# A change to a kernel

A Trainium2 kernel in raw Bass. Each change is traced through the code before it is run; then its result is given, and at the end why.

## The inputs

From the reference program:

~~~python
D_MODEL = 1024
BATCH = 1
SEQ = 1024
DEPTH = 1
DEC_BATCH = 8
DEC_SEQ = 8
PAST_LEN = 8192
PAGE_SIZE = 128
D_PLE = 256
A_HEADS = 8
A_HEAD_DIM = 64
A_WIDTH = A_HEADS * A_HEAD_DIM
DECAY_LORA = 64
AAA_LORA = 64
GATE_LORA = 128
GN_EPS_RWKV = 64e-5
B_HEADS = 4
B_QK_DIM = 64
B_V_DIM = 128
B_QK_WIDTH = B_HEADS * B_QK_DIM
B_WIDTH = B_HEADS * B_V_DIM
RET_CHUNK = 128
ROPE_BASE = 10000.0
GN_EPS = 1e-5
MIX_WIDTH = A_WIDTH + B_WIDTH
SHIFT_WIDTH = 3 * A_WIDTH + DECAY_LORA + AAA_LORA + GATE_LORA
IN_WIDTH = SHIFT_WIDTH + 2 * B_QK_WIDTH + 2 * B_WIDTH
N_GROUPS = 4
EXPERTS_PER_GROUP = 4
N_EXPERTS = N_GROUPS * EXPERTS_PER_GROUP
D_EXPERT = 256
TOP_K_INNER = 2
DEEPNORM_ALPHA = (2 * DEPTH) ** 0.25
DEEPNORM_BETA = (8 * DEPTH) ** -0.25
LN_EPS = 1e-5
kernel_name = "hybrid_rwkv7_retention_hmoe_step"
~~~

The reference program's inputs, by name, type and shape:

~~~text
x_prompt: float32 [1, 1024, 1024]
x_sample: float32 [8, 8, 1024]
p_prompt: float32 [1, 1, 1024, 256]
p_sample: float32 [1, 8, 8, 256]
state_wkv: float32 [1, 8, 8, 64, 64]
state_shift: float32 [1, 8, 1024]
state_ret: float32 [1, 8, 4, 64, 128]
w_in: float32 [1, 1024, 3328]
mu_shift: float32 [1, 1792]
w_decay_up: float32 [1, 64, 512]
decay_base: float32 [1, 512]
w_aaa_up: float32 [1, 64, 512]
aaa_base: float32 [1, 512]
w_gate_up: float32 [1, 128, 512]
k_k: float32 [1, 512]
k_a: float32 [1, 512]
r_k: float32 [1, 8, 64]
lnx_g: float32 [1, 8, 64]
lnx_b: float32 [1, 8, 64]
ret_gn_g: float32 [1, 4, 128]
ret_gn_b: float32 [1, 4, 128]
w_out: float32 [1, 1024, 1024]
ln1_g: float32 [1, 1024]
ln1_b: float32 [1, 1024]
router_coarse_w: float32 [1, 1024, 4]
router_coarse_b: float32 [1, 4]
router_fine_w: float32 [1, 1024, 16]
router_fine_b: float32 [1, 16]
expert_w1: float32 [1, 16, 1024, 256]
expert_w3: float32 [1, 16, 1024, 256]
expert_w2: float32 [1, 16, 256, 1024]
ln2_g: float32 [1, 1024]
ln2_b: float32 [1, 1024]
w_ple: float32 [1, 256, 1024]
w_ple_gate: float32 [1, 1024, 1024]
ple_norm_g: float32 [1, 1024]
~~~

## The kernel

This version passes the check below. Parts that the changes do not touch are left out, as marked.

~~~python
from contextlib import ExitStack
import numpy as np
import concourse.bass as bass
from concourse import mybir
F32 = mybir.dt.float32
F16 = mybir.dt.float16
U32 = mybir.dt.uint32
I32 = mybir.dt.int32
ALU = mybir.AluOpType
ACT = mybir.ActivationFunctionType
AX = mybir.AxisListType.X
P = 128
D = 1024
KD = D // P
# ... lines 15 to 18 left out
HA, NA = 8, 64
WA = HA * NA
HB, NK, NV = 4, 64, 128
SHIFT_W = 3 * WA + 64 + 64 + 128
# ... lines 23 to 30 left out
NT = SEQ // P
# ... lines 32 to 40 left out
LEVELS = 7
# ... lines 42 to 56 left out
VEC = ["decay_base", "aaa_base", "k_k", "k_a", "r_k", "lnx_g", "lnx_b", "ret_gn_g", "ret_gn_b"]
VEC_OFF = dict(zip(VEC, range(0, WA * 9, WA)))
VEC_N = WA * 9
# ... lines 60 to 141 left out
        self.sem = ctx.enter_context(nc.semaphore(name)) if ctx is not None else nc.alloc_semaphore(name)
# ... lines 143 to 146 left out
    def at(self, t, j=None):
        return (t * self.per + (self.per if j is None else j) + (1 if self.primed else 0)) * self.by
# ... lines 149 to 152 left out
def project(nc, soft, arena, x_all, w_mixed, w_plain, mu, proj, wx, ws, load_next):
# ... lines 154 to 156 left out
    kp = KD // pieces
    half = NSLICE // 4
    assert per % nb == 0 and nb % 2 == 0 and TILES // 2 >= pieces and NSLICE == 8 and MIXED == 4
    with ExitStack() as ctx:
# ... lines 161 to 194 left out
        with nc.Block() as block:
# ... lines 196 to 232 left out
            def _(pe):
                def two_slices(i, mixed):
                    width, s0 = wide[mixed], 0 if mixed else MIXED
                    for q in range(per):
# ... lines 237 to 246 left out
                        for k in range(KD):
                            if m == 0 and k % kp == 0:
                                pe.wait_ge(w_lo, (s0 + 2 * i + u) * pieces + k // kp + 1)
# ... lines 250 to 282 left out
            def _(act):
# ... lines 284 to 286 left out
                def split_w(s, c):
                    u, r, mixed = s % 2, slice(kp * c, kp * c + kp), s < MIXED
# ... lines 289 to 316 left out
            def _(dve):
# ... lines 318 to 320 left out
                def split_w(s, c):
                    dve.wait_ge(w_hi, s * pieces + c + 1)
                    u, r, mixed = s % 2, slice(kp * c, kp * c + kp), s < MIXED
# ... lines 324 to 354 left out
class Arena:
    PARTS = (("sh", SHIFT_W), ("curB", IN_W - SHIFT_W), ("fc", FC_N), ("bt", WA), ("kt", WA), ("gate", WA), ("kh", HB * NK),
             ("wlo", WA), ("wga", WA), ("mc", MC_N), ("mtu", HA * HALF), ("rest", HALF + P // 8))
    def __init__(self, nc, ctx):
        self.all = ctx.enter_context(nc.sbuf_tensor("arena", [P, sum(w for _, w in self.PARTS)], F32))
        at = 0
# ... lines 361 to 386 left out
def mixer(nc, const, arena, proj, fconst, s0T_d, r0_d, yT_d, wkv_p, ret_p, wkv_s, ret_s, w_out, wo_in, wx, ws, sorted_h):
    signals = []
    with ExitStack() as ctx:
# ... lines 390 to 403 left out
        sh = with_arena("sh", SHIFT_W)
        curB = with_arena("curB", IN_W - SHIFT_W)
        loraT = sb("loraT", [P, 2 * P])
        lw = sb("lw", [P, WA])
        ga = sb("ga", [P, WA])
        gate = with_arena("gate", WA)
        kk = sb("kk", [P, WA])
        kp = sb("kp", [P, WA])
        t1 = sb("t1", [P, WA])
        t3 = sb("t3", [P, WA])
        e1 = sb("e1", [P, WA])
        e2 = sb("e2", [P, WA])
        e3 = sb("e3", [P, WA])
# ... lines 417 to 419 left out
        bt = with_arena("bt", WA)
        kt = with_arena("kt", WA)
        bonus = two("bonus", [P, HA])
# ... lines 423 to 435 left out
        L, M, MT, X = ([z[:, 4 * g:4 * g + 4] for g in range(2)] for z in (L_all, M_all, MT_all, X_all))
        MTu = [z.rearrange("p (h t) -> p h t", h=HA) for z in (sb("mtu", [P, HA * HALF]), arena.part["mtu"])]
        spread = sb("spread", [TS, 3, WA])
# ... lines 439 to 441 left out
        S = sb("S", [P, HA // 2, NA])
        S0 = sb("S0", [P, HA // 2, 2, NA])
        R = sb("R", [P, HB // 2, 2, NV])
        t2 = sb("t2", [P, WA])
        y = sb("y", [P, HA + HB * 2, NA])
        sq = sb("sq", [P, WA])
        sg = sb("sg", [P, WA])
# ... lines 449 to 452 left out
        rv_spread = [past[0:TS, 512 * n:512 * n + 512] for n in range(3)] + [z[0:TS] for z in (kk, kp, t3, ga, e3)]
# ... lines 454 to 462 left out
        def v(name, width=WA):
            return vec[:, VEC_OFF[name]:VEC_OFF[name] + width]
        eye_c = mcs[:, MC_EYE:MC_EYE + HALF]
        def heads(x, n):
            return x.rearrange("p (h d) -> p h d", h=n)
# ... lines 468 to 479 left out
        bonus_d = sig("bonus_d", 3)
# ... lines 481 to 554 left out
        def later(t, n):
            return not isinstance(t, int) or t >= n
        @block.sync
        def _(sp):
            def load(t, u, k, sample=False):
                if later(t, 2):
# ... lines 561 to 563 left out
                if sample:
                    rows = proj[SAMPLE0:SAMPLE0 + DB * (DS + 1)].rearrange("(b t) c -> b t c", b=DB)
                    sp.dma_start(sh[u][0:TS, :], rows[:, 1:, 0:SHIFT_W]).then_inc(rwkv_in[u].sem, 16)
                    sp.dma_start(past[0:TS, :], rows[:, :DS, IN_W:]).then_inc(rwkv_in[u].sem, 16)
                    sp.dma_start(curB[u][0:TS, :], rows[:, 1:, SHIFT_W:IN_W]).then_inc(ret_in[u].sem, 16)
                else:
                    own = proj[1:1 + SEQ].rearrange("(n p) c -> n p c", p=P)[t]
                    sp.dma_start(sh[u][:], own[:, 0:SHIFT_W]).then_inc(rwkv_in[u].sem, 16)
# ... lines 572 to 587 left out
            load(NT, 0, NT // 2, sample=True)
# ... lines 589 to 612 left out
        def _(pe):
            mm = nc.tensor.matmul
            def f_loraT(t, u):
                pe.wait_ge(lora_d.sem, lora_d.at(t))
                pe.wait_ge(exp_a.sem, exp_a.at(t, 0))
                if later(t, 1):
                    pe.wait_ge(sc_d.sem, sc_d.at(t - 1))
                    pe.wait_ge(loff_a.sem, loff_a.at(t - 1))
                if later(t, 2):
                    pe.wait_ge(yT_a.sem, yT_a.at(t - 3))
                nc.tensor.transpose(B[0][:, 0:P], sh[u][:, 3 * WA:3 * WA + P], ident[:])
                nc.tensor.transpose(B[0][:, P:2 * P], sh[u][:, 3 * WA + P:3 * WA + 2 * P], ident[:]).then_inc(loraT_p.sem, 1)
# ... lines 625 to 641 left out
            def turn(t, u):
                srcs = [(e2, scaled_d, 4), (bt[u], scaled_d, 1), (e1, scaled_d, 3), (kt[u], scaled_d, 2)]
                for n, (src, s, j) in enumerate(srcs):
                    pe.wait_ge(s.sem, s.at(t, j))
                    if n >= 2:
                        pe.wait_ge(turn_a.sem, turn_a.at(t, n - 1))
                    for q in range(4):
                        m = nc.tensor.transpose(B[2 + n % 2][:, q * P:(q + 1) * P], src[:, q * P:(q + 1) * P], ident[:])
                    m.then_inc(turn_p.sem, 1)
                    if n == 2:
                        lower(t)
                pe.wait_ge(rot_d.sem, rot_d.at(t))
                pe.wait_ge(turn_a.sem, turn_a.at(t, 3))
                for q in range(4):
                    src = rot[:, q * P:(q + 1) * P] if q < 2 else qh[:, (q - 2) * P:(q - 1) * P]
                    m = nc.tensor.transpose(B[2][:, q * P:(q + 1) * P], src, ident[:])
                m.then_inc(turn_p.sem, 1)
                pe.wait_ge(turn_a.sem, turn_a.at(t, 4))
                for q in range(2):
                    m = nc.tensor.transpose(B[3][:, q * P:(q + 1) * P], rot[:, (q + 2) * P:(q + 3) * P], ident[:])
                m.then_inc(turn_p.sem, 1)
            def lower(t):
                pe.wait_ge(turn_a.sem, turn_a.at(t, 2))
                pe.wait_ge(exp_a.sem, exp_a.at(t))
                if later(t, 2):
# ... lines 667 to 673 left out
                if later(t, 1):
# ... lines 675 to 689 left out
            def grams(t, q):
# ... lines 691 to 693 left out
                elif q == 1:
                    pe.wait_ge(state_d.sem, state_d.at(t, 0))
                    if later(t, 1):
# ... lines 697 to 714 left out
            def level(t, j, last=LEVELS - 1, between=None):
                n = 2 * (j - 1)
                for g in range(2):
                    if j == 1:
                        pe.wait_ge(l_a.sem, l_a.at(t, g + 1))
                        pe.wait_ge(m0_d.sem, m0_d.at(t, g + 1))
                        pe.wait_ge(turn_a.sem, turn_a.at(t, 6))
                    else:
                        pe.wait_ge(m_d.sem, m_d.at(t, n - 2 + g + 1))
                    nc.tensor.nop(nofuse=True)
                    for h in range(4):
                        for c in (lo, hi):
                            m = mm(B[2 + g][c, h * HALF:(h + 1) * HALF], L[g][c, h], M[g][c, h], start=True, stop=True)
                    m.then_inc(x_p.sem, 1)
                if j == 1:
                    grams(t, 2)
                    pe.wait_ge(gram_d.sem, gram_d.at(t, 4))
                if between is not None:
                    between()
                for g in range(2):
                    pe.wait_ge(x_a.sem, x_a.at(t, n + g + 1))
                    if j == 1:
                        pe.wait_ge(m0_d.sem, m0_d.at(t, 2 + g + 1))
                    else:
                        pe.wait_ge(mt_d.sem, mt_d.at(t, n - 2 + g + 1))
                    nc.tensor.nop(nofuse=True)
                    if j < last:
                        for h in range(4):
                            for c in (lo, hi):
                                m = mm(B[4 + g][c, h * HALF:(h + 1) * HALF], MT[g][c, h], X[g][c, h], start=True, stop=True)
                        m.then_inc(m_p.sem, 1)
                    for h in range(4):
                        for c in (lo, hi):
                            m = mm(B[6 + g][c, h * HALF:(h + 1) * HALF], X[g][c, h], MT[g][c, h], start=True, stop=True)
                    m.then_inc(mt_p.sem, 1)
                    if j == 1 and g == 0:
                        grams(t, 3)
                if j == 1:
                    scores(t)
# ... lines 754 to 768 left out
            def chunk(t, u, i, sample, last):
                n = TS if sample else P
                vA, vB = sh[u], curB[u]
                pe.wait_ge(mt_d.sem, mt_d.at(t, 2 * last if sample else None))
                if not sample:
                    pe.wait_ge(state_d.sem, state_d.at(t, 0))
                for h in range(HB):
                    q, r = h // 2, slice(64 * (h % 2), 64 * (h % 2) + 64)
                    o = B[6][0:n, h * NV:(h + 1) * NV]
                    if sample:
# ... lines 779 to 781 left out
                    m = mm(o, scT[0:n, h, 0:n], vB[0:n, 512 + h * NV:512 + (h + 1) * NV], start=False, stop=sample or h % 2 == 1)
                m.then_inc(o_p.sem, 1)
                if not sample:
# ... lines 785 to 789 left out
                pe.wait_ge(x_a.sem, x_a.at(t, 2 * last if sample else None))
                value = [vA[0:n, 2 * WA + h * NA:2 * WA + (h + 1) * NA] for h in range(HA)]
                cols = [slice(h * NA, (h + 1) * NA) for h in range(HA)]
                if sample:
# ... lines 794 to 803 left out
                if later(t, 1):
                    turn_y(t - 1, 0)
                pe.wait_ge(w_a.sem, w_a.at(t))
                if not sample:
                    pe.wait_ge(mtu_g.sem, mtu_g.at(t))
                for h in range(HA):
                    if sample:
# ... lines 811 to 815 left out
                if later(t, 1):
                    turn_y(t - 1, 1)
                if sample:
                    token_sums(vblk_d, vnew_p, kt[u], rv_spread, (0, 1))
                pe.wait_ge(u_a.sem, u_a.at(t))
                pe.wait_ge(m_d.sem, m_d.at(t, 2 * last - 2 if sample else None))
                if not sample:
# ... lines 823 to 827 left out
                if sample:
# ... lines 829 to 878 left out
            def turn_y(t, n):
                s, b = ((yb_d, 1), (ya_d, 0))[n]
                if n == 0:
                    pe.wait_ge(exp_a.sem, exp_a.at(NT if later(t, NT - 1) and isinstance(t, int) else t + 2))
# ... lines 883 to 896 left out
            def body(t, u, i):
                turn(t, u)
                grams(t, 0)
                grams(t, 1)
                level(t, 1)
                level(t, 2, between=lambda: lower_off(t))
                level(t, 3)
                level(t, 4, between=lambda: f_loraT(t + 1, 1 - u))
                f_z(t + 1, 1 - u)
                level(t, 5)
# ... lines 907 to 911 left out
            def end():
                turn(NT, 0)
# ... lines 914 to 916 left out
                level(NT, 1, LEVELS_S - 1)
                ret_sums(0)
                ret_sums(1)
                level(NT, 2, LEVELS_S - 1)
# ... lines 921 to 927 left out
        def _(act):
            fn = nc.scalar.activation
            cp = nc.scalar.copy
            def f_lora(t, u):
                act.wait_ge(mix_d.sem, mix_d.at(t))
                w, g = sh[u][:, 3 * WA:3 * WA + 64], sh[u][:, 3 * WA + P:3 * WA + 2 * P]
# ... lines 934 to 946 left out
            def f_gate(t, u):
                act.wait_ge(z_p.sem, z_p.at(t, 3))
                if later(t, 2):
# ... lines 950 to 960 left out
            def turn(t):
                outs = [(arT[:, :, 0], 2, 512), (bT[:], 3, 512), (arT[:, :, 1], 2, 512), (kT[:], 3, 512), (qT[:], 2, 512), (kTr[:], 3, 256)]
                for n, (out, b, w) in enumerate(outs):
                    act.wait_ge(turn_p.sem, turn_p.at(t, n + 1))
                    cp(out, B[b][:, 0:w].rearrange("p (q t) -> p q t", t=P)).then_inc(turn_a.sem, 1)
                    if n == 2:
                        act.wait_ge(l_p.sem, l_p.at(t))
                        for g in range(2):
                            cp(L[g][:], B[g][:, 0:4 * HALF].rearrange("p (h t) -> p h t", t=HALF)).then_inc(l_a.sem, 1)
            def level(t, j, between=None):
                for g in range(2):
                    n = 2 * (j - 1) + g + 1
                    if g == 1 and between is not None:
                        between()
                    act.wait_ge(x_p.sem, x_p.at(t, n))
                    if j > 1:
                        act.wait_ge(mt_p.sem, mt_p.at(t, n - 2))
                    cp(X[g][:], B[2 + g][:, 0:4 * HALF].rearrange("p (h t) -> p h t", t=HALF)).then_inc(x_a.sem, 1)
# ... lines 979 to 994 left out
            def silu_in(t, u):
                if later(t, 1):
                    act.wait_ge(yb_d.sem, yb_d.at(t - 1))
                fn(sg[:], curB[u][:, 1024:1536], ACT.Tanh, scale=0.5).then_inc(sil_a.sem, 1)
            def tail(t, u, n, sample):
                if not sample:
# ... lines 1001 to 1003 left out
                if sample:
                    silu_in(t, u)
                if later(t, 1):
# ... lines 1007 to 1009 left out
                if later(t, 1):
                    turn_y(t - 1, 1)
                act.wait_ge(yb_d.sem, yb_d.at(t, 3))
                fn(sq[:], y[:, 8:16].rearrange("p h d -> p (h d)"), ACT.Square).then_inc(sq_a.sem, 1)
            def fetch(t, u, m):
                at = (u + m) % 2
                act.dma_start(raw[at], wx[EARLY_CHUNKS + TILE_CHUNKS * t + m]).then_inc(raw_in[at].sem, 16)
            def put(t, u, m):
                act.wait_ge(pair_d.sem, pair_d.at(t, m + 1))
                at = (u + m) % 2
                act.dma_start(ws[EARLY_CHUNKS + TILE_CHUNKS * t + m], pair[at]).then_inc(pair_out[at].sem, 16)
            def has_chunks(t):
                return not (isinstance(t, int) and t == NT - 1)
            def renew(t, u):
                if later(t, 1):
                    put(t - 1, 1 - u, TILE_CHUNKS - 1)
                if has_chunks(t):
                    if later(t, 1):
                        fetch(t, u, 0)
                    fetch(t, u, 1)
            def swap(t, u, m):
                if has_chunks(t):
                    put(t, u, m)
                    if m + 2 < TILE_CHUNKS:
                        fetch(t, u, m + 2)
            def chunk(t, u, i, m):
                if not has_chunks(t):
                    return
                at, earlier = (u + m) % 2, TILE_CHUNKS * i + (TILE_CHUNKS * u + m) // 2
                if later(t, 1) or m >= 2:
                    act.wait_ge(pair_out[at].sem, 16 * earlier)
                act.wait_ge(raw_in[at].sem, 16 * (earlier + 1))
                split_hi(nc.scalar, pair[at][:, 0], raw[at], W_SCALE).then_inc(pair_a.sem, 1)
            def eye(t):
                if later(t, 1):
                    act.wait_ge(x_p.sem, x_p.at(t - 1))
                for g in range(2):
                    cp(M[g][:], eye_c.unsqueeze(1).broadcast_to([P, 4, HALF])).then_inc(eye_a.sem, 1)
            def square_a(t):
                act.wait_ge(ya_d.sem, ya_d.at(t, 3))
                fn(t2[:], y[:, 0:8].rearrange("p h d -> p (h d)"), ACT.Square).then_inc(sq_a.sem, 1)
            def turn_y(t, n):
                if n == 0:
                    act.wait_ge(yT_out.sem, yT_out.at(t, 0))
                act.wait_ge(yT_p.sem, yT_p.at(t, n + 1))
                cp(yT[:, 4 - 4 * n:8 - 4 * n], B[1 - n][:].rearrange("p (k t) -> p k t", t=P)).then_inc(yT_a.sem, 1)
            def start():
                yT_a.prime(act)
                fetch(0, 0, 0)
                const.wait(act)
                eye(0)
                f_lora(0, 0)
                f_kksq(0)
                f_loraT(0)
                f_z(0, 0)
# ... lines 1065 to 1072 stand in the diff
                level(t, 2)
                lower_off(t)
                chunk(t, u, i, 0)
                chunk(t, u, i, 1)
                level(t, 3, lambda: swap(t, u, 0))
                f_lora(t + 1, 1 - u)
                swap(t, u, 1)
                f_kksq(t + 1)
                level(t, 4)
# ... lines 1082 to 1089 stand in the diff
                swap(t, u, 2)
                swap(t, u, 3)
                tail(t, u, P, False)
                eye(t + 1)
                chunk(t, u, i, 4)
            def end():
                turn(NT)
                sample_o()
                square_a(NT - 1)
                sample_w()
                level(NT, 1)
                level(NT, 2)
                tail(NT, 0, TS, True)
                square_a(NT)
                turn_y(NT, 0)
                turn_y(NT, 1)
            tiles(act, start, body, end)
        @block.vector
        def _(dve):
            tt = nc.vector.tensor_tensor
            ts = nc.vector.tensor_scalar
            stt = nc.vector.scalar_tensor_tensor
            def f_mix(t, u, k):
                dve.wait_ge(rwkv_in[u].sem, (k + 1) * 32)
                tt(sh[u][:], sh[u][:], past[:], ALU.add).then_inc(mix_d.sem, 1)
            def f_lora(t, u):
                dve.wait_ge(lora_a.sem, lora_a.at(t))
                g = sh[u][:, 3 * WA + P:3 * WA + 2 * P]
                ts(g, g, 0.5, 0.5, ALU.mult, ALU.add).then_inc(lora_d.sem, 1)
            def f_kk1(t, u):
                dve.wait_ge(mix_d.sem, mix_d.at(t))
                tt(kk[:], sh[u][:, WA:2 * WA], v("k_k"), ALU.mult).then_inc(kk_d.sem, 1)
                dve.wait_ge(kksq_a.sem, kksq_a.at(t))
                nc.vector.tensor_reduce(ss[:], heads(e3[:], HA), AX, ALU.add).then_inc(kk_d.sem, 1)
                dve.wait_ge(kk_d.sem, kk_d.at(t, 2))
                ts(ss[:], ss[:], 1e-24, None, ALU.max).then_inc(kk_d.sem, 1)
            def f_z(t):
                dve.wait_ge(z_p.sem, z_p.at(t, 1))
                tt(lw[:], B[1][:], v("decay_base"), ALU.add).then_inc(z_d.sem, 1)
                dve.wait_ge(z_p.sem, z_p.at(t, 2))
                tt(ga[:], B[0][:], v("aaa_base"), ALU.add).then_inc(z_d.sem, 1)
            def f_lwa(t):
                dve.wait_ge(tz_a.sem, tz_a.at(t, 1))
                ts(lw[:], lw[:], 1.0, W_CONST / 2, ALU.add, ALU.mult).then_inc(lwa_d.sem, 1)
                dve.wait_ge(tz_a.sem, tz_a.at(t, 2))
                ts(ga[:], ga[:], 0.5, 0.5, ALU.mult, ALU.add).then_inc(lwa_d.sem, 1)
            def f_kk2(t, u):
                dve.wait_ge(rn_g.sem, rn_g.at(t))
                tt(heads(kk[:], HA), heads(kk[:], HA), over(rn[:], NA), ALU.mult).then_inc(kk_d.sem, 1)
                dve.wait_ge(lwa_d.sem, lwa_d.at(t))
                dve.wait_ge(kk_d.sem, kk_d.at(t, 4))
                tt(bt[u][:], kk[:], ga[:], ALU.mult).then_inc(kk_d.sem, 1)
                if later(t, 2):
                    dve.wait_ge(ya_d.sem, ya_d.at(t - 2))
                stt(t1[:], ga[:], -1.0, v("k_a"), ALU.add, ALU.mult).then_inc(kk_d.sem, 1)
                dve.wait_ge(kk_d.sem, kk_d.at(t, 6))
                stt(kp[:], t1[:], 1.0, sh[u][:, WA:2 * WA], ALU.add, ALU.mult).then_inc(kk_d.sem, 1)
            def f_scale(t, u):
                dve.wait_ge(exp_a.sem, exp_a.at(t, 2))
                dve.wait_ge(kk_d.sem, kk_d.at(t, 7))
                tt(bt[u][:], bt[u][:], e3[:], ALU.mult).then_inc(scaled_d.sem, 1)
                tt(kt[u][:], kp[:], e3[:], ALU.mult).then_inc(scaled_d.sem, 1)
# ... lines 1152 to 1163 stand in the diff
                x = curB[u][:, 0:512].rearrange("p (n d) -> p n d", d=32)
                cos = fc[u][:, FC_COS:FC_COS + 32].unsqueeze(1).broadcast_to([P, 16, 32])
# ... lines 1166 to 1171 stand in the diff
                tt(r4[:, :, 0], a4[:, :, 0], b4[:, :, 1], ALU.subtract).then_inc(rot_d.sem, 1)
                tt(r4[:, :, 1], b4[:, :, 0], a4[:, :, 1], ALU.add).then_inc(rot_d.sem, 1)
                dve.wait_ge(rot_d.sem, rot_d.at(t, 4))
                for out, c0, col in ((qh, 0, FC_CROSS), (kh[u], 256, FC_KDEC)):
                    tt(heads(out[:], HB), heads(rot[:, c0:c0 + 256], HB), over(fc[u][:, col:col + HB], NK), ALU.mult).then_inc(rot_d.sem, 1)
            def lowers(t, c):
                m0 = c[:, MC_M0:MC_M0 + HALF].bitcast(U32).unsqueeze(1).broadcast_to([P, 4, HALF])
                dve.wait_ge(eye_a.sem, eye_a.at(t))
                dve.wait_ge(l0_p.sem, l0_p.at(t))
                dve.nop(nofuse=True)
                for g in range(2):
                    nc.vector.copy_predicated(M[g][:], m0, B[6 + g][:, 0:4 * HALF].rearrange("p (h t) -> p h t", t=HALF)).then_inc(m0_d.sem, 1)
                up = c[:, MC_LVL:MC_LVL + HALF].bitcast(U32).unsqueeze(1).broadcast_to([P, 4, HALF])
                dve.wait_ge(eye_g.sem, eye_g.at(t))
                for g in range(2):
                    dve.wait_ge(l_a.sem, l_a.at(t, g + 1))
                    dve.nop(nofuse=True)
                    nc.vector.copy_predicated(MT[g][:], up, L[g][:]).then_inc(m0_d.sem, 1)
            def grams(t, q, c):
                for h in (2 * q, 2 * q + 1):
                    dve.wait_ge(gram_p.sem, gram_p.at(t, h + 1))
                    tt(G[:, h].rearrange("p a b -> p (a b)"), B[(4 if q == 1 else 0) + h % 2][:, 0:3 * P], c[:, MC_GRAM:MC_GRAM + 3 * P], ALU.mult).then_inc(gram_d.sem, 1)
            def scores(t, c):
                dve.wait_ge(sc_p.sem, sc_p.at(t))
                for o in range(2):
                    dmask = c[:, MC_D + 256 * o:MC_D + 256 * o + 256].rearrange("p (h t) -> p h t", h=2)
                    tt(scT[:, o::2], B[o][:, 0:256].rearrange("p (h t) -> p h t", h=2), dmask, ALU.mult).then_inc(sc_d.sem, 1)
            def decayed_state(t, u):
                dve.wait_ge(exp_a.sem, exp_a.at(t))
                dve.wait_ge(state_d.sem, state_d.at(t, 0))
                for o in range(2):
                    r = slice(64 * o, 64 * o + 64)
                    decay = em[u][r, :, 0].unsqueeze(2).broadcast_to([64, 4, NA])
                    tt(S0[r, :, o], S[r], decay, ALU.mult).then_inc(s0_d.sem, 1)
            def level(t, j, c, last=LEVELS - 1):
                b, pairs = 1 << j, HALF >> (j + 1)
                def half(x, side):
                    return x.rearrange("p h (n two b) -> p h n two b", two=2, b=b)[:, :, :, side]
                def product(bank, side):
                    return half(bank[:, 0:4 * HALF].rearrange("p (h t) -> p h t", t=HALF), side)
                def own(at):
                    at += pair_at(j)
                    return c[:, at:at + pairs].bitcast(U32).unsqueeze(1).unsqueeze(3).broadcast_to([P, 4, pairs, b])
                for g in range(2):
                    n = 2 * (j - 1) + g + 1
                    if j == 1:
                        grams(t, 2 + g, c)
                    if j < last:
                        dve.wait_ge(m_p.sem, m_p.at(t, n))
                        dve.nop(nofuse=True)
                        nc.vector.copy_predicated(half(M[g], 0), own(MC_MM), product(B[4 + g], 0)).then_inc(m_d.sem, 1)
                    dve.wait_ge(mt_p.sem, mt_p.at(t, n))
                    dve.nop(nofuse=True)
                    nc.vector.copy_predicated(half(MT[g], 1), own(MC_MT), product(B[6 + g], 1)).then_inc(mt_d.sem, 1)
            def level6(t):
                dve.wait_ge(mt_p.sem, mt_p.at(t, 2 * MASKED + 1))
                dve.wait_ge(mtu_g.sem, mtu_g.at(t, 1))
                nc.vector.tensor_copy(MTu[1][lo], B[6][lo].rearrange("p (h d) -> p h d", d=64)).then_inc(mt_d.sem, 1)
            def moments(s, t, off, n, width, bank, dst):
                dve.wait_ge(bank[0].sem, bank[0].at(t))
                src = heads(bank[1][:], n)
                nc.vector.tensor_reduce(mean[:, off:off + n], src, AX, ALU.add).then_inc(s.sem, 1)
                dve.wait_ge(s.sem, s.at(t, 1))
                ts(mean[:, off:off + n], mean[:, off:off + n], 1.0 / width, None, ALU.mult).then_inc(s.sem, 1)
                dve.wait_ge(s.sem, s.at(t, 2))
                tt(dst, src, over(mean[:, off:off + n], width), ALU.subtract).then_inc(s.sem, 1)
            def variance(s, t, step, off, n, width, sqv, sq_step, eps):
                dve.wait_ge(sq_a.sem, sq_a.at(t, sq_step))
                nc.vector.tensor_reduce(var[:, off:off + n], heads(sqv[:], n), AX, ALU.add).then_inc(s.sem, 1)
                dve.wait_ge(s.sem, s.at(t, step))
                ts(var[:, off:off + n], var[:, off:off + n], 1.0 / width, eps, ALU.mult, ALU.add).then_inc(s.sem, 1)
            yA, yB = y[:, 0:8], y[:, 8:16].rearrange("p (h a) d -> p h (a d)", a=2)
            flatB, flatA = y[:, 8:16].rearrange("p h d -> p (h d)"), y[:, 0:8].rearrange("p h d -> p (h d)")
            def moments_b(t):
                if later(t, 1):
                    dve.wait_ge(yT_p.sem, yT_p.at(t - 1))
                moments(yb_d, t, HA, HB, NV, (o_p, B[6]), yB)
# ... lines 1249 to 1255 stand in the diff
                dve.wait_ge(dr_p.sem, dr_p.at(t))
                for h in range(HB):
                    q, r = h // 2, slice(64 * (h % 2), 64 * (h % 2) + 64)
                    stt(R[r, q, h % 2], R[r, q, h % 2], c[r, MC_CDEC + q:MC_CDEC + q + 1], B[7][r, q * NV:(q + 1) * NV], ALU.mult, ALU.add).then_inc(state_d.sem, 1)
                dve.wait_ge(ds_p.sem, ds_p.at(t))
                for o in range(2):
                    r = slice(64 * o, 64 * o + 64)
                    tt(S[r], B[5][r, 0:4 * NA].rearrange("p (q d) -> p q d", q=4), S0[r, :, o], ALU.add).then_inc(state_d.sem, 1)
                dve.wait_ge(state_d.sem, state_d.at(t, 6))
                tt(S[:], S[:], over(em[u][:, :, 1], NA), ALU.mult).then_inc(state_d.sem, 1)
                chunk(t, u, 4)
                moments_a(t, u, False)
            def norms1b(t):
                variance(yb_d, t, 4, HA, HB, NV, sq, 1, GN_EPS_B)
            def norms1a(t):
                variance(ya_d, t, 5, 0, HA, NA, t2, 2, GN_EPS_A)
            def norms1(t):
                norms1b(t)
                norms1a(t)
            def norms2(t):
                dve.wait_ge(rs_g.sem, rs_g.at(t, 1))
                tt(yB, yB, over(rs[:, HA:HA + HB], NV), ALU.mult).then_inc(yb_d.sem, 1)
                dve.wait_ge(yb_d.sem, yb_d.at(t, 6))
                tt(flatB, flatB, v("ret_gn_g"), ALU.mult).then_inc(yb_d.sem, 1)
                dve.wait_ge(yb_d.sem, yb_d.at(t, 7))
                tt(flatB, flatB, v("ret_gn_b"), ALU.add).then_inc(yb_d.sem, 1)
                gated_b(t)
            def gated_b(t):
                dve.wait_ge(yb_d.sem, yb_d.at(t, 8))
                stt(flatB, flatB, 0.5, sg[:], ALU.mult, ALU.mult).then_inc(yb_d.sem, 1)
            def scaled_a(t):
                dve.wait_ge(rs_g.sem, rs_g.at(t, 2))
                tt(yA, yA, over(rs[:, 0:HA], NA), ALU.mult).then_inc(ya_d.sem, 1)
                dve.wait_ge(ya_d.sem, ya_d.at(t, 7))
                tt(flatA, flatA, v("lnx_g"), ALU.mult).then_inc(ya_d.sem, 1)
                dve.wait_ge(ya_d.sem, ya_d.at(t, 8))
                tt(flatA, flatA, v("lnx_b"), ALU.add).then_inc(ya_d.sem, 1)
                dve.wait_ge(ya_d.sem, ya_d.at(t, 9))
                tt(flatA, flatA, t1[:], ALU.add).then_inc(ya_d.sem, 1)
            def gated_a(t, u):
                dve.wait_ge(gate_a.sem, gate_a.at(t))
                dve.wait_ge(ya_d.sem, ya_d.at(t, 10))
                tt(flatA, flatA, gate[u][:], ALU.mult).then_inc(ya_d.sem, 1)
            def norms3(t, u):
                scaled_a(t)
                gated_a(t, u)
# ... lines 1302 to 1307 stand in the diff
                        out = rv_spread[4 * half + h].rearrange("p (b d) -> p b d", b=4)
                        m = tt(out, src, blk_s[:, 4 * half:4 * half + 4].unsqueeze(2).broadcast_to([TS, 4, NV]), ALU.mult)
                        if h % 2 == 1:
                            m.then_inc(rblk_d.sem, 1)
            def ret_new(half):
                for q in range(2):
                    dve.wait_ge(rnew_p.sem, 2 * half + q + 1)
                    st = r0[:, 4 * half:4 * half + 4, q]
                    stt(st, st, mcs[:, MC_CDEC + q:MC_CDEC + q + 1], B[q][:].rearrange("p (b d) -> p b d", b=4), ALU.mult, ALU.add).then_inc(rnew_d.sem, 1)
            def head_spread(dst, source, done):
                for h in range(HA):
                    out = dst[h].rearrange("p (b d) -> p b d", b=DB)
                    m = tt(out, source(h).unsqueeze(1).broadcast_to([TS, DB, NA]), blk_s.unsqueeze(2).broadcast_to([TS, DB, NA]), ALU.mult)
                    if h % 2 == 1:
                        m.then_inc(done.sem, 1)
            def v_spread():
                dve.wait_ge(rnew_p.sem, 4)
                head_spread(rv_spread, lambda h: sh[0][0:TS, 2 * WA + h * NA:2 * WA + (h + 1) * NA], vblk_d)
            def v_sum(pairs):
                for j in pairs:
                    dve.wait_ge(vnew_p.sem, j + 1)
                    tt(s0T[:, :, j], B[(5, 7, 2, 3)[j]][:].rearrange("p (b d) -> p b d", b=DB), s0T[:, :, j], ALU.add).then_inc(vsum_d.sem, 1)
            def u_spreads():
                dve.wait_ge(u_a.sem, u_a.at(NT))
                dve.wait_ge(x_p.sem, x_p.at(NT, 2 * (LEVELS_S - 1)))
                dve.wait_ge(mt_p.sem, mt_p.at(NT, 2 * (LEVELS_S - 1)))
                head_spread(u_spread, lambda h: usb[0:TS, h], ublk_d)
            def u_sum(pairs):
                for j in pairs:
                    dve.wait_ge(unew_p.sem, j + 1)
                    st = s0T[:, :, j]
                    tt(st, B[(5, 7, 2, 3)[j]][:].rearrange("p (b d) -> p b d", b=DB), st, ALU.add).then_inc(usum_d.sem, 1)
                    dve.wait_ge(usum_d.sem, j + 1)
                    tt(st, st, over(em[0][:, j], NA), ALU.mult).then_inc(unew_d.sem, 1)
            def chunk(t, u, m):
                if isinstance(t, int) and t == NT - 1:
                    return
                at = (u + m) % 2
                dve.wait_ge(pair_a.sem, pair_a.at(t, m + 1))
                split_lo(nc.vector, pair[at][:, 1], raw[at], W_SCALE, pair[at][:, 0]).then_inc(pair_d.sem, 1)
            def start():
                nc.vector.memset(S[:], 0.0).then_inc(s_zero.sem, 1)
                nc.vector.memset(R[:], 0.0).then_inc(s_zero.sem, 1)
                nc.vector.memset(S0[:], 0.0).then_inc(s_zero.sem, 1)
                dve.wait_ge(s_zero.sem, 3)
                state_d.prime(dve)
                ya_d.prime(dve)
                const.wait(dve)
                f_mix(0, 0, 0)
                f_lora(0, 0)
                f_kk1(0, 0)
# ... lines 1359 to 1366 stand in the diff
                grams(t, 1, mc)
                level(t, 1, mc)
                scores(t, mc)
                decayed_state(t, u)
# ... lines 1371 to 1376 stand in the diff
                level(t, 3, mc)
                f_lora(t + 1, 1 - u)
                f_kk1(t + 1, 1 - u)
                if later(t, 1):
                    gated_b(t - 1)
                    scaled_a(t - 1)
                level(t, 4, mc)
                f_z(t + 1)
                chunk(t, u, 2)
                chunk(t, u, 3)
                if later(t, 1):
                    gated_a(t - 1, 1 - u)
                level(t, 5, mc)
# ... lines 1390 to 1399 stand in the diff
                grams(NT, 1, mcs)
                level(NT, 1, mcs, LEVELS_S - 1)
                scores(NT, mcs)
                ret_new(0)
                norms1(NT - 1)
                ret_new(1)
                norms2(NT - 1)
                level(NT, 2, mcs, LEVELS_S - 1)
                norms3(NT - 1, 1)
                v_spread()
                moments_b(NT)
                v_sum((0, 1))
                norms1b(NT)
                u_spreads()
                v_sum((2, 3))
                moments_a(NT, 0, True)
                u_sum((0, 1))
                norms1a(NT)
                norms2(NT)
                u_sum((2, 3))
                norms3(NT, 0)
            tiles(dve, start, body, end)
        @block.gpsimd
        def _(pool):
            tt = nc.gpsimd.tensor_tensor
            def f_rn(t):
                pool.wait_ge(kk_d.sem, kk_d.at(t, 3))
                tt(rn[:], ss[:], halves[:, 0:HA], ALU.pow).then_inc(rn_g.sem, 1)
            def eye(t):
                if later(t, 1):
                    pool.wait_ge(mt_p.sem, mt_p.at(t - 1))
                pool.nop(nofuse=True)
                nc.gpsimd.tensor_copy(MT_all[:], eye_c.unsqueeze(1).broadcast_to([P, HA, HALF])).then_inc(eye_g.sem, 1)
            def diagonal(t):
                pool.wait_ge(mt_d.sem, mt_d.at(t, 2 * MASKED))
                pool.nop(nofuse=True)
                nc.gpsimd.tensor_copy(MTu[1], MT_all[:]).then_inc(mtu_g.sem, 1)
                tt(MTu[0], MT_all[:], mc[:, MC_LO:MC_LO + 1].unsqueeze(2).broadcast_to([P, HA, HALF]), ALU.mult).then_inc(mtu_g.sem, 1)
            def tail(t, u):
                pool.wait_ge(sil_a.sem, sil_a.at(t))
                tt(sg[:], sg[:], one[:].broadcast_to([P, WA]), ALU.add).then_inc(sil1_g.sem, 1)
                pool.wait_ge(sil1_g.sem, sil1_g.at(t))
                tt(sg[:], sg[:], curB[u][:, 1024:1536], ALU.mult).then_inc(sil_g.sem, 1)
            def norms(t):
                pool.wait_ge(yb_d.sem, yb_d.at(t, 5))
                tt(rs[:, HA:], var[:, HA:], halves[:, 0:HB], ALU.pow).then_inc(rs_g.sem, 1)
                pool.wait_ge(ya_d.sem, ya_d.at(t, 6))
                tt(rs[:, 0:HA], var[:, 0:HA], halves[:, 0:HA], ALU.pow).then_inc(rs_g.sem, 1)
            def scaled_b(t):
                rows = y[:, 8:16].rearrange("p (h a) d -> p h (a d)", a=2)
                flat = y[:, 8:16].rearrange("p h d -> p (h d)")
# ... lines 1451 to 1464 left out
            def body(t, u, i):
                if later(t, 1):
# ... lines 1467 to 1492 left out
def merge(nc, soft, x_rows, shift_p, shift_s, yT_d, wo, wo_in, w_router, vec2, ident_d, ident, halves, h_rows, h_dram, logits, rc, rconst, rc_in):
    pieces = 4
    kp = KD // pieces
    with ExitStack() as ctx:
# ... lines 1497 to 1526 left out
        with nc.Block() as block:
# ... lines 1528 to 1534 left out
            def pieces_of(half):
                for c in range(pieces):
                    r, cols = slice(kp * c, kp * c + kp), slice(512 * half, 512 * half + 512)
# ... lines 1538 to 1577 left out
            def _(pe):
                def mix(t, u, i):
                    pe.wait_ge(y_lo.sem, y_lo.at(t))
                    for half in range(2):
                        for k in range(KD):
                            if isinstance(t, int) and t == 0 and k % kp == 0:
                                pe.wait_ge(wo_lo.sem, pieces * half + k // kp + 1)
# ... lines 1585 to 1587 left out
                def turn(t, u):
                    pe.wait_ge(h_d.sem, h_d.at(t))
                    for half in range(2):
                        pe.wait_ge(turn_a.sem, turn_a.at(t, 0))
                        for q in range(4):
                            k = 4 * half + q
                            m = nc.tensor.transpose(B[4 + half][:, q * P:(q + 1) * P], h[u][:, k * P:(k + 1) * P], ident[:])
                        m.then_inc(turn_p.sem, 1)
# ... lines 1596 to 1604 left out
                with pe.Fori(0, NT // 2) as i:
                    mix(2 * i + 1, 1, i)
                    turn(2 * i, 0)
                    router(2 * i, 0)
                    mix(2 * i + 2, 0, i + 1)
                    turn(2 * i + 1, 1)
                    router(2 * i + 1, 1)
                turn(NT, 0)
# ... lines 1613 to 1669 left out
def route(nc, soft, weights, logits, h_rows, rc, rc_in, slot_u, weight, tile_expert, done_at, sorted_h):
    n = TILES
    with ExitStack() as ctx:
# ... lines 1673 to 1698 left out
        with nc.Block() as block:
# ... lines 1700 to 1726 left out
            def _(dve):
# ... lines 1728 to 1733 left out
                def first_max(out, x, floor):
                    then(tt(pr[:], x, floor, ALU.is_ge))
                    then(tt(pr[:], pr[:], prio.unsqueeze(1).broadcast_to([P, n, 4]), ALU.mult))
                    then(red(pm[:], pr[:], AX, ALU.max))
# ... lines 1738 to 1741 left out
                then(red(cmax[:], coarse, AX, ALU.max))
# ... lines 1743 to 1746 left out
                then(red(f4[:], prod[:].rearrange("p n g j -> p n j g"), AX, ALU.add))
                then(red(v1[:], f4[:], AX, ALU.max))
# ... lines 1749 to 1751 left out
                then(red(v2[:], d[:], AX, ALU.max))
# ... lines 1753 to 1767 left out
                then(red(ntl[:], cmp[:], AX, ALU.add))
                before = rc[:, RC_LT:RC_LT + NE * NE].rearrange("p (a b) -> p a b", a=NE)
                then(tt(tri16[:], before, ntl[:].unsqueeze(1).broadcast_to([P, NE, NE]), ALU.mult))
                then(red(tb[:], tri16[:], AX, ALU.add))
# ... lines 1772 to 1775 left out
                for k in range(2):
                    then(tt(hit[:], slot[:], flat[k], ALU.mult))
                    then(red(slot_f[:, k], hit[:], AX, ALU.add))
# ... lines 1779 to 1785 left out
                then(red(te[:], cmp2[:], AX, ALU.add))
# ... lines 1787 to 1789 left out
                then(red(z[:], ex[:], AX, ALU.add))
# ... lines 1791 to 1813 left out
def experts(nc, soft, weights, ident, tile_expert, done_at, sorted_h, sorted_y, const, w_ple, w_pgate, vec3):
# ... lines 1815 to 1818 left out
    sh, sy = (x.rearrange("(j p) d -> j p d", p=P) for x in (sorted_h, sorted_y))
    with ExitStack() as ctx:
# ... lines 1821 to 1845 left out
        with nc.Block() as block:
            def tiles(eng, step, turn=None, rest=None):
                with eng.Fori(0, NJ // AHEAD - 1) as i:
                    for b in range(1, AHEAD + 1):
                        step(AHEAD * i + b, b, i)
                    if turn is not None:
                        turn(i)
# ... lines 1853 to 1873 left out
            def _(pool):
                for u in range(AHEAD):
                    pool.dma_start(x[u][:], sh[u]).then_inc(x_in[u].sem, 16)
                const.load(pool, w_ple, vec3)
                with pool.Fori(0, NJ // AHEAD - 1) as i:
                    const.load_part(pool, w_pgate, i)
                    for u in range(AHEAD):
                        j = AHEAD * i + u
                        pool.wait_ge(turn_p.sem, turn_p.at(j))
                        pool.dma_start(x[u][:], sh[j + AHEAD]).then_inc(x_in[u].sem, 16)
                const.load_part(pool, w_pgate, KD - 1)
            @block.tensor
            def _(pe):
                mm = nc.tensor.matmul
                def turn(j, b, i):
                    w, u = b % AHEAD, b % 2
                    pe.wait_ge(x_in[w].sem, (i + b // AHEAD + 1) * 16)
                    for half in range(2):
                        if not (isinstance(j, int) and j == 0):
                            pe.wait_ge(x_d.sem, x_d.at(j - 1, half + 1))
                        for q in range(4):
                            k = 4 * half + q
                            m = nc.tensor.transpose(B[2 + half][:, q * P:(q + 1) * P], x[w][:, k * P:(k + 1) * P], ident[:])
                        m.then_inc(turn_p.sem, 1)
# ... lines 1898 to 1934 left out
                def step(j, b, i):
                    old = expert_of(j - 1)
                    turn(j + 1, b + 1, i)
# ... lines 1938 to 1941 left out
                turn(0, 0, 0)
                up(0, 0, expert_of(0))
                turn(1, 1, 0)
# ... lines 1945 to 2064 left out
def finish(nc, soft, const, ident, halves, h_dram, slot_u, weight, sorted_y, pT_d, out_d):
    with ExitStack() as ctx:
# ... lines 2067 to 2083 left out
        turn_b, gate_b = ([ctx.enter_context(nc.psum_tensor(f"fi_{n}{b}", [P, 512], F32)) for b in range(2)] for n in ("turn", "gate"))
# ... lines 2085 to 2101 left out
        with nc.Block() as block:
# ... lines 2103 to 2154 left out
            def _(pe):
# ... lines 2156 to 2167 left out
                def turn(t):
                    pe.wait_ge(h_d.sem, h_d.at(t))
                    for half in range(2):
                        if t > 0:
                            pe.wait_ge(turn_d.sem, turn_d.at(t - 1, half + 1))
                        for c in range(4):
                            n = 4 * half + c
                            m = nc.tensor.transpose(turn_b[half][:, c * P:(c + 1) * P], h[t % 3][:, n * P:(n + 1) * P], ident[:])
                        m.then_inc(turn_p.sem, 1)
# ... lines 2177 to 2185 left out
                turn(0)
                for t in range(TILES):
                    gated(t, 0)
                    if t < NT:
                        turn(t + 1)
# ... lines 2191 to 2288 left out
def program(nc, a, o):
# ... lines 2290 to 2292 left out
    sorted_h = nc.dram_tensor("sorted_h", (SLOTS, D), F32, kind="Internal").ap()
    sorted_y = nc.dram_tensor("sorted_y", (SLOTS, D), F32, kind="Internal").ap()
# ... lines 2295 to 2376 left out
~~~

## The check

Each version is built for the chip and then run in the instruction-level simulator with its race detector on. The run must end, and the outputs must be finite and agree with the reference within bounds. A version can fail by a data race, a semaphore race, a deadlock, NaN or inf, wrong values, a read of memory that it has not written, or a refusal by the build. The simulator fills memory that was never written with NaN and refuses most reads of bytes that still belong to an earlier tile.

## Change 1, to the kernel above

~~~diff
--- before.py
+++ after.py
@@ -1065,8 +1065,8 @@
                 f_gate(0, 0)
                 f_exp(0, 0)
             def body(t, u, i):
+                turn(t)
                 renew(t, u)
-                turn(t)
                 if later(t, 1):
                     square_a(t - 1)
                 level(t, 1)
@@ -1082,8 +1082,8 @@
                 f_loraT(t + 1)
                 chunk(t, u, i, 2)
                 chunk(t, u, i, 3)
+                level(t, 5)
                 f_z(t + 1, 1 - u)
-                level(t, 5)
                 f_gate(t + 1, 1 - u)
                 level6(t)
                 f_exp(t + 1, 1 - u)
@@ -1152,12 +1152,13 @@
                 tt(e1[:], e1[:], sh[u][:, 0:WA], ALU.mult).then_inc(scaled_d.sem, 1)
                 dve.wait_ge(exp_a.sem, exp_a.at(t, 3))
                 stt(e2[:], kk[:], -1.0, e2[:], ALU.mult, ALU.mult).then_inc(scaled_d.sem, 1)
+            def f_bonus(t, u):
                 dve.wait_ge(rot_d.sem, rot_d.at(t))
-                tt(t1[:], sh[u][:, 0:WA], kp[:], ALU.mult).then_inc(bonus_d.sem, 1)
+                tt(t3[:], sh[u][:, 0:WA], kp[:], ALU.mult).then_inc(bonus_d.sem, 1)
                 dve.wait_ge(bonus_d.sem, bonus_d.at(t, 1))
-                tt(t1[:], t1[:], v("r_k"), ALU.mult).then_inc(bonus_d.sem, 1)
+                tt(t3[:], t3[:], v("r_k"), ALU.mult).then_inc(bonus_d.sem, 1)
                 dve.wait_ge(bonus_d.sem, bonus_d.at(t, 2))
-                nc.vector.tensor_reduce(bonus[u][:], heads(t1[:], HA), AX, ALU.add).then_inc(bonus_d.sem, 1)
+                nc.vector.tensor_reduce(bonus[u][:], heads(t3[:], HA), AX, ALU.add).then_inc(bonus_d.sem, 1)
             def f_rot(t, u, k):
                 dve.wait_ge(ret_in[u].sem, (k + 1) * 32)
                 dve.wait_ge(kk_d.sem, kk_d.at(t, 7))
@@ -1166,6 +1167,8 @@
                 sin = fc[u][:, FC_SIN:FC_SIN + 32].unsqueeze(1).broadcast_to([P, 16, 32])
                 a4, b4 = (z[:].rearrange("p (h two d) -> p h two d", two=2, d=32) for z in (t3, t1))
                 r4 = rot[:].rearrange("p (h two d) -> p h two d", two=2, d=32)
+                if later(t, 1):
+                    dve.wait_ge(bonus_d.sem, bonus_d.at(t - 1))
                 tt(t3[:].rearrange("p (n d) -> p n d", d=32), x, cos, ALU.mult).then_inc(rot_d.sem, 1)
                 tt(t1[:].rearrange("p (n d) -> p n d", d=32), x, sin, ALU.mult).then_inc(rot_d.sem, 1)
                 dve.wait_ge(rot_d.sem, rot_d.at(t, 2))
@@ -1249,7 +1252,7 @@
             def moments_a(t, u, sample):
                 moments(ya_d, t, 0, HA, NA, (y_p, B[4]), yA)
                 dve.wait_ge(sil_g.sem, sil_g.at(t))
-                dve.wait_ge(bonus_d.sem, bonus_d.at(t if sample else t + 1))
+                dve.wait_ge(bonus_d.sem, bonus_d.at(t))
                 tt(heads(t1[:], HA), heads(sh[u][:, 2 * WA:3 * WA], HA), over(bonus[u][:], NA), ALU.mult).then_inc(ya_d.sem, 1)
             def tail(t, u, c):
                 moments_b(t)
@@ -1302,6 +1305,7 @@
             blk_s = mcs[0:TS, MC_BLK:MC_BLK + DB]
             def ret_spread():
                 dve.wait_ge(exp_a.sem, exp_a.at(NT))
+                dve.wait_ge(bonus_d.sem, bonus_d.at(NT))
                 for half in range(2):
                     for h in range(HB):
                         src = curB[0][0:TS, 512 + h * NV:512 + (h + 1) * NV].unsqueeze(1).broadcast_to([TS, 4, NV])
@@ -1359,8 +1363,8 @@
                 f_z(0)
                 f_lwa(0)
                 f_kk2(0, 0)
+                f_scale(0, 0)
                 f_rot(0, 0, 0)
-                f_scale(0, 0)
             def body(t, u, i):
                 lowers(t, mc)
                 grams(t, 0, mc)
@@ -1371,6 +1375,7 @@
                 if later(t, 1):
                     norms1(t - 1)
                 level(t, 2, mc)
+                f_bonus(t, u)
                 chunk(t, u, 0)
                 f_mix(t + 1, 1 - u, i + u)
                 chunk(t, u, 1)
@@ -1390,10 +1395,11 @@
                 f_lwa(t + 1)
                 f_kk2(t + 1, 1 - u)
                 level6(t)
+                f_scale(t + 1, 1 - u)
                 f_rot(t + 1, 1 - u, i + u)
-                f_scale(t + 1, 1 - u)
                 tail(t, u, mc)
             def end():
+                f_bonus(NT, 0)
                 ret_spread()
                 lowers(NT, mcs)
                 grams(NT, 0, mcs)
~~~

### Trace

1. The hunks in order.
 - ACT body head: `turn(t)` now precedes `renew(t, u)`. Touches turn_p, turn_a, l_a, B[0..3], and the raw/pair DMAs.
 - ACT: `level(t, 5)` precedes `f_z(t + 1, 1 - u)`. Touches x_p, x_a, B[2], B[3], tz_a.
 - DVE: the bonus product leaves `f_scale`, becomes `f_bonus`, and works in t3 instead of t1.
 - DVE `f_rot`: new wait on `bonus_d.at(t - 1)` before t3 is written.
 - `moments_a`: waits `bonus_d.at(t)` for every tile.
 - `ret_spread`: new wait `bonus_d.at(NT)`.
 - start and body: `f_scale` precedes `f_rot`. `f_bonus(t, u)` follows `level(t, 2, mc)`, and `f_bonus(NT, 0)` opens `end`.

2. ACT `turn` before `renew`. Could `turn(t)` need something that `renew` starts? It waits for turn_p and l_p. PE's `turn(t)` waits on scaled_d (tile t, produced in body t-1), turn_a and rot_d. DVE produces rot_d(t) in body t-1 before `tail`. `lower(t)` waits for turn_a 2, which ACT gives before it waits for l_p. None of these printed waits names raw_in, pair_d or pair_out. DVE's first `chunk(t, u, 0)` comes after level 2, and ACT's matching `chunk` comes after its own level 2, hence after `renew` in either order.
 Are the fetches still safe? For t=1, u=1: `put(0, 0, 4)` if TILE_CHUNKS is 5 waits for pair_d 5 of tile 0, and only then do fetches into raw[1] and raw[0] follow. That sequence lies wholly inside `renew`, and the earlier `swap` calls stay before it. At t=0 only `fetch(0, 0, 1)` is issued. For t=NT-1, `has_chunks` stops the fetches. The order inside `renew` is intact.

3. ACT `level(t, 5)` before `f_z(t+1)`. Is there a ring? ACT level 5 waits x_p 9 and 10 and mt_p 7 and 8. PE level 5 waits m_d and mt_d of level 4, which DVE issues before its `f_z(t + 1)`. But PE runs its own `f_z(t + 1, 1 - u)` before level 5, so that must not need ACT's tanh. DVE's `f_z` reads B[1] and B[0] into lw and ga on z_p 1 and 2 and raises z_d; the PSUM banks are emptied by DVE, not by ACT. ACT's `f_loraT(t + 1)` still precedes level 5. PE's `f_z` body is left out, so a wait there on tz_a of the same tile cannot be excluded by reading, but no printed data flow calls for one.
 DVE takes tz_a only in `f_lwa(t + 1)`, after its `level(t, 5, mc)`. Thus DVE level 5 needs ACT level 5, then ACT `f_z` gives tz_a, then `f_lwa` goes on. That chain is acyclic. DVE's `chunk(t, u, 2)` and `chunk(t, u, 3)` depend on ACT chunks that come before the swapped pair.

4. t3 in `f_bonus`. The writers and readers printed are `f_rot` (writes t3, reads it as a4), `f_bonus`, and `rv_spread`.
 - t=0: start runs `f_scale(0,0)`, `f_rot(0,0,0)` without the new wait. Body 0 runs `f_bonus(0,0)`, which waits `rot_d.at(0)`, the full count, so both a4 reads are complete before `tt(t3[:], sh[u][:, 0:WA], kp[:]...)`.
 - The second op waits bonus_d.at(0,1)=1, the reduce waits 2, and the count ends at 3.
 - `f_rot(1)` in body 0 waits `bonus_d.at(0)`=3, so the reduce has finished reading t3.
 - Middle, t=4: `f_rot(5)` waits 15, given by `f_bonus(4)` earlier in body 4. With a symbolic t, `later` is true, and t+1 is at least 1.
 - Last, NT: `f_rot(NT)` waits 3*NT, and `f_bonus(NT)` brings 3*(NT+1).
 Each wait is met by an earlier instruction of DVE's own queue, so no self-deadlock arises.

5. Does kp survive to the later read? `f_kk2(t, u)` writes kp in body t-1; the next writer is `f_kk2(t + 1)`, late in body t after level 5. `f_bonus(t)` reads it after level 2 of body t. The RAW side was waited with `kk_d.at(t, 7)` in `f_scale(t)`. The read is complete before `f_kk2(t + 1)`, because the second bonus op waits for count 1 of the tile.

6. Does sh[u] survive? `f_bonus(t)` reads columns 0:WA of sh[u], later than before. `f_mix(t + 1, 1 - u)` and `f_lora(t + 1, 1 - u)` write the other buffer. For t up to NT-3 the next write to sh[u] is the SP load for t+2, one DMA over `own[:, 0:SHIFT_W]`. Its waits (561 to 563) are left out. That same DMA also overwrites the value columns 2*WA:3*WA, which `moments_a(t)` reads on DVE in body t's `tail`, after `f_bonus(t)` and behind `bonus_d.at(t)`. Any guard that covers that read also covers the bonus read.

7. t1 after the weaker wait in `moments_a`. Formerly t1 held bonus(t+1) work, so the wait was for t+1. Now the last user of t1 before `moments_a(t)` is `f_rot(t + 1)`, which writes it and reads b4. The last two rot ops stand behind `dve.wait_ge(rot_d.sem, rot_d.at(t, 4))`, in that call for tile t+1, so the b4 reads are complete. `f_kk2`'s t1 was read by kp, and `f_rot` waits kk_d 7. After `moments_a(t)`, `scaled_a(t)` adds t1 in body t+1, and `f_kk2(t + 2)` waits `ya_d.at(t)` before overwriting. So `bonus_d.at(t)` is now only needed for bonus[u], and it names exactly that tile. With the old t+1 it would have hung, since `f_bonus(t + 1)` comes in the next body.

8. `f_scale` before `f_rot`. Does anything need rot_d(t+1) before exp_a(t+1)? Outside `f_rot` itself, the rot_d waiters printed are PE `turn(t + 1)`, in the next body, and `f_bonus`. `f_scale` formerly waited for the same exp_a counts ahead of `tail`, so exp_a of t+1 already had to be reachable at that point. `f_scale` touches bt, kt, e1, e2, kp, e3, kk and sh[u]; `f_rot` touches t3, t1, rot, qh, kh[u], curB[u] and fc[u]. They are disjoint. rot itself is overwritten later than before, so PE `turn(t)`'s reads are even further behind: DVE has waited mt_p of levels that PE issues after `turn(t)`.

9. The end. `ret_spread` writes kk, kp, t3, ga and e3 through rv_spread[3:]. `f_bonus(NT, 0)` last reads t3 and kp, and `dve.wait_ge(bonus_d.sem, bonus_d.at(NT))` closes both. kk and e3 were read in `f_scale(NT)`, earlier on the same engine, so that wait, on the increment of a later DVE instruction, covers those reads too. `moments_a(NT, 0, True)` waits 3*(NT+1), already reached. `norms3(NT - 1, 1)` reads t1 before `moments_a(NT)` writes it.
 Is the sample's bonus finite? It uses the same rows of sh[0] and kp as before the move. The values are unchanged, since t3 only replaces t1 as scratch.

10. Operands: all are SBUF fp32 [P, 512] starting at partition 0, so the Trainium skill's warning about inputs in different quadrants does not apply. No allocation changes.

11. Weighing: no fault appears in the printed lines. The riskiest new access is the t3 scratch shared by `f_bonus(t)` and `f_rot(t + 1)`, closed by `dve.wait_ge(bonus_d.sem, bonus_d.at(t - 1))` one way and `rot_d.at(t)` the other. The remaining doubt is in unprinted waits on bonus_d or tz_a. The version is expected to pass.

Verdict before the run: it passes the check (chance of passing: 88 in 100).

### Result

The version passed the check. It also gave the right result on a Trainium2 chip.

## Why change 1 passed

A near version failed with a data race:

~~~text
RaceCondition: Single-core race (core 0)
WRITE(mx_t3) without proper synchronization with prior op READ(mx_t3) which is DVE instruction #937, but this WRITE is only synchronized with DVE instructions through #936.
Prior Instruction I-8178 : DVE TensorReduce wait:S[mx_bonus_d]>=26 out=[dt.float32@mx_bonus0_set:[[8, 128], [1, 8]]] in=[dt.float32@mx_t3_set:[[512, 128], [64, 8], [1, 64]]] op=AluOpType.add axis=AxisListType.X  update:S[mx_bonus_d]++1
[cut]
~~~

From that version to this one:

~~~diff
--- before.py
+++ after.py
@@ -1168,4 +1168,6 @@
                 a4, b4 = (z[:].rearrange("p (h two d) -> p h two d", two=2, d=32) for z in (t3, t1))
                 r4 = rot[:].rearrange("p (h two d) -> p h two d", two=2, d=32)
+                if later(t, 1):
+                    dve.wait_ge(bonus_d.sem, bonus_d.at(t - 1))
                 tt(t3[:].rearrange("p (n d) -> p n d", d=32), x, cos, ALU.mult).then_inc(rot_d.sem, 1)
                 tt(t1[:].rearrange("p (n d) -> p n d", d=32), x, sin, ALU.mult).then_inc(rot_d.sem, 1)
@@ -1304,4 +1306,5 @@
             def ret_spread():
                 dve.wait_ge(exp_a.sem, exp_a.at(NT))
+                dve.wait_ge(bonus_d.sem, bonus_d.at(NT))
                 for half in range(2):
                     for h in range(HB):
~~~

The change makes t3 the scratch of `f_bonus`, and in `end` the call `f_bonus(NT, 0)` now stands directly before `ret_spread()`. The list `rv_spread` holds three pieces of past, then kk, kp, t3, ga, e3, so t3 is entry 5, written at half 1, h 1. The tile's last bonus operation is the `tensor_reduce` that still reads t3.

The line that keeps the order is `dve.wait_ge(bonus_d.sem, bonus_d.at(NT))` in `ret_spread`. With `sig("bonus_d", 3)` and NT = 8, the count is 27, reached only when that reduce completes.

The near version lacked it. It also lacked the wait in `f_rot`, but that one reaches only `bonus_d.at(NT - 1)`, 24, and no `f_rot` follows the reduce of tile NT. The message names the reader: a TensorReduce waiting `mx_bonus_d` >= 26, which is 3·8 + 2, so tile NT. The write of mx_t3 was synchronized only through #936, the reduce being #937. The message does not print the writing instruction; in the printed DVE code the first write of t3 after that reduce is the t3 entry of `rv_spread` in `ret_spread`. `exp_a.at(NT)` orders nothing on DVE after `f_scale`.

The rule comes from the message: a later write on the same engine, here DVE, needs a wait or an explicit drain covering the earlier read. The Vector page measures same-engine read-after-write without a semaphore as stale; it measures no such write-after-read. The near version on a chip: not run.

The trace in hindsight. The forecast was right. Step 9 decided it: it found `ret_spread` writing t3 behind the reduce of `f_bonus(NT, 0)` and closed it with `bonus_d.at(NT)`, the pair that the message points to. Step 11 ranked the `f_rot` pair as riskiest; the near version lacked that wait too, yet the race printed is with the reduce of tile NT, which comes after the last `f_rot`.

Step 10 is false where it says "all are SBUF fp32 [P, 512]": the reduce writes `bonus[u]`, declared `[P, HA]`, which is 128 by 8.

Steps 3 and 6 rested partly on left-out lines: PE's `f_z` body and the SP load's waits. The pass settles both doubts for the simulator, with no deadlock and no race, and the separate chip run gave the right result.

To carry over. When a computation is moved to a later point and given a scratch buffer that other code reuses, look for every alias of that buffer, such as an entry in a list of spare tiles, and check that each next writer waits for a count that covers the last reader's completion.
